# Hybrid transformer layer: windowed and forgetting attention, then squared-ReLU MLP

A Trainium2 kernel in Tile, and a series of changes to it. Each change is traced through the code, then its result is given.

For its projections and MLP products, the kernel splits each fp32 operand into a float32r high part and a float32r remainder, and sums three TensorE products per block in PSUM. A first projection fills `q0`, `wa1_tile` fills `q3` and the gate inputs `z`, and `qknorm` normalises the heads in place. `heads_a` runs the windowed heads tile by tile; each `scores_a` appends a mark, and `fill` pops waiting work, such as the projections for the second attention and the output products, from the front of `fillers`. The MLP then forms seven block products per level (`up`, `down`), with PSUM tiles drawn by `bank` from eight tags. Tiles come from tagged pools; reads and writes are ordered by tracked dependencies in code order, and `tc.issue_after` adds placement edges on one engine.

## The inputs

The reference program's inputs, by name, type and shape:

~~~text
x: float32 [1, 1024, 1024]
attn_norm_g: float32 [1024]
w_in: float32 [1024, 2312]
b_forget: float32 [8]
q_norm_a: float32 [64]
k_norm_a: float32 [64]
sink_logits: float32 [8]
q_norm_b: float32 [64]
k_norm_b: float32 [64]
w_out: float32 [1024, 1024]
mlp_norm_g: float32 [1024]
w_up: float32 [1024, 4096]
w_down: float32 [4096, 1024]
~~~

## The kernel

This version passes the check below. Parts that the changes do not touch are left out, as marked.

~~~python
import math
from contextlib import ExitStack, nullcontext
import concourse.bass as bass
import concourse.tile as tile
from concourse import mybir
from concourse._compat import with_exitstack
F32 = mybir.dt.float32
F32R = mybir.dt.float32r
BF16 = mybir.dt.bfloat16
AF = mybir.ActivationFunctionType
ALU = mybir.AluOpType
AX = mybir.AxisListType
PSUM = bass.MemoryType.PSUM
P = 128
D = 1024
S = 1024
KT = D // P
NT = S // P
HD = 64
NH = 8
FF = 4096
NF = FF // P
NJ = NF // 2
EPS = 1e-6
WN = 392
WL = 416
NW = 7
NWARM = 7
HPO = 8000
HPA = 5000
NU = 4
NS = 4
DEPTH = 2
LAST_CS = (slice(0, 256), slice(256, 512))
LAST = (6, 7, 0, 1, 2, 3, 4, 5)
ORDER_B = (0, 2, 1, 3)
ORDER_END = (1, 3, 0, 2)
PACE = (
# ... lines 39 to 44 left out
SPLITS = ((0, 4), (0, 7), (1, 1), (1, 4), (1, 6), (2, 5), (3, 3))
BIG = 1e30
@with_exitstack
def hybrid_layer(
    ctx: ExitStack,
    tc: tile.TileContext,
    xT: bass.AP,
    x: bass.AP,
    vecs: bass.AP,
    w_a0: bass.AP,
    w_a1: bass.AP,
    w_b: bass.AP,
    w_o: bass.AP,
    w_u: bass.AP,
    w_d: bass.AP,
    yT: bass.AP,
):
    nc = tc.nc
    def mm(out, lhsT, rhs, start, stop):
        return nc.tensor.matmul(out, lhsT, rhs, start=start, stop=stop)
    def split(hi, lo, src, hi_eng, lo_eng):
        if hi_eng is nc.scalar:
            hi_eng.copy(hi, src)
        else:
            hi_eng.tensor_copy(hi, src)
        return lo_eng.tensor_tensor(out=lo, in0=src, in1=hi.bitcast(F32), op=ALU.subtract)
    def rsqrt(pool, out, t, shape, tag):
        r0 = pool.tile(shape, F32, tag=tag + "r0", name="r0")
        u = pool.tile(shape, F32, tag=tag + "u", name="u")
        nc.scalar.activation(r0, t, AF.Ln)
        nc.scalar.activation(r0, r0, AF.Exp, scale=-0.5)
        nc.vector.tensor_tensor(out=u, in0=r0, in1=r0, op=ALU.mult)
        nc.vector.tensor_tensor(out=u, in0=u, in1=t, op=ALU.mult)
        nc.vector.tensor_scalar(
            out=u, in0=u, scalar1=-0.5, scalar2=1.5, op0=ALU.mult, op1=ALU.add
        )
        nc.vector.tensor_tensor(out=out, in0=r0, in1=u, op=ALU.mult)
    cp = ctx.enter_context(tc.tile_pool(name="cp", bufs=1))
    ident = cp.tile([P, P], F32, name="ident")
    nc.gpsimd.memset(ident, 0.0)
    nc.gpsimd.affine_select(
        out=ident, in_=ident, pattern=[[-1, P]], compare_op=ALU.not_equal,
        fill=1.0, base=0, channel_multiplier=1,
    )
    ones1 = cp.tile([P, 1], F32, name="ones1")
    nc.vector.memset(ones1, 1.0)
    vt = cp.tile([P, 68], F32, name="vt")
# ... lines 92 to 94 left out
    nsnk = cp.tile([P, NH], F32, name="nsnk")
    gqk = cp.tile([P, 2], F32, name="gqk")
    def small_vectors():
        nc.vector.tensor_scalar_mul(nsnk, snk, -1.0)
        for i in range(2):
            nc.vector.tensor_tensor(
                out=gqk[:, i : i + 1], in0=vec[:, 2 * i : 2 * i + 1],
                in1=vec[:, 2 * i + 1 : 2 * i + 2], op=ALU.mult,
            )
        nc.vector.tensor_scalar_mul(gqk, gqk, -0.25 / math.sqrt(HD))
    rstd = cp.tile([P, NT], F32, name="rstd")
    ep2 = cp.tile([P, NT], F32, name="ep2")
    rqk = cp.tile([P, NT, 6], F32, name="rqk")
# ... lines 108 to 114 left out
    nm_a, dn_a = (cp.tile([P, NH, NT], F32, name=name) for name in ("nm_a", "dn_a"))
    dn_b = [cp.tile([P, 2, NT], F32, name=f"dn_b{i}") for i in range(2)]
    o = {"zl": ctx.enter_context(
        tc.tile_pool(name="zl", bufs=1, side="left", reuse_waits="tile")
    )}
    def slot(tag, name, shape, dt=F32, pool=None):
        pool = o[pool or ("zx" if tag == "w6" else "zw" if tag[0] == "w" else "zl")]
        return pool.tile([P] + shape, dt, tag=tag, name=name, bufs=1)
    X = [
# ... lines 124 to 126 left out
    def x_part(j, k, rows):
        c, r0 = divmod(rows.start, 512)
        return X[c][k // 2][:, j, k % 2, r0 : r0 + rows.stop - rows.start]
    st_in = ExitStack()
    wp = st_in.enter_context(tc.tile_pool(name="wp", bufs=1, side="left"))
    at = ExitStack()
    ap1 = at.enter_context(tc.tile_pool(name="ap1", bufs=1, side="right"))
    ap2 = at.enter_context(tc.tile_pool(name="ap2", bufs=1, side="right"))
    ap3 = at.enter_context(tc.tile_pool(name="ap3", bufs=1, side="right"))
    qk_t = lambda name: ap1.tile([P, NT, 384], F32, tag="qk", name=name, bufs=2)
    def w_tiles(n):
        w = wp.tile([P, 2 * WL], F32R, tag="w", name="w", bufs=8)
        wr = wp.tile([P, WN], F32, tag="wr", name="wr", bufs=3)
        lo = 384 if n == 384 else 400
        return wr, w[:, :n], w[:, lo : lo + n]
    st0 = ExitStack()
    ps0 = st0.enter_context(tc.tile_pool(name="ps0", bufs=1, space=PSUM))
    qps = [ps0.tile([P, 512], F32, name=f"qps{t}") for t in range(NT)]
    warm = ap2.tile([P, 512], BF16, tag="u", name="warm", bufs=NU)
# ... lines 146 to 149 left out
    for k in range(KT):
        xr = ap2.tile([P, S], F32, tag="s", name="xr", bufs=NS)
# ... lines 152 to 154 left out
        if k == 0:
            nc.sync.dma_start(wr[:, :385], w_a0[:, k, :])
        for i, cs in enumerate(pieces):
            eng = nc.scalar if k == 0 and i == 0 else nc.sync
            eng.dma_start(xr[:, cs], xT[k * P : (k + 1) * P, cs])
            if k and i == 0:
                nc.sync.dma_start(wr[:, :385], w_a0[:, k, :])
        if k == 0:
            nc.scalar.preload_act_table_set("natural_log_exp_and_others")
        if k == 2:
            nc.scalar.dma_start(vt[:, :28], vecs)
        split(wh, wl, wr[:, :384], nc.vector, nc.gpsimd if k else nc.vector)
        for cs in pieces:
            hi, lo = (x_part(j, k, cs) for j in range(2))
            nc.scalar.activation(hi, xr[:, cs], AF.Copy, scale=ga)
            last_x = nc.vector.scalar_tensor_tensor(
                out=lo, in0=xr[:, cs], scalar=ga,
                in1=hi.bitcast(F32), op0=ALU.mult, op1=ALU.subtract,
            )
        if k == 2:
            small_vectors()
        passes = ((0, wh), (0, wl), (1, wh))
        order = (
            [(t, j) for j in range(3) for t in range(NT)] if k == 0
            else [(t, j) for t in (range(NT) if k < KT - 1 else LAST) for j in range(3)]
        )
        for t, j in order:
            part_, w_ = passes[j]
            mm(
                qps[t][:, :384], x_part(part_, k, slice(t * P, (t + 1) * P)), w_,
                k == 0 and j == 0, k == KT - 1 and j == 2,
            )
    q0 = qk_t("q0")
    for t in LAST:
        eng = (nc.vector.tensor_copy, nc.scalar.copy)[t % 2]
        eng(q0[:, t, :], qps[t][:, :384])
    st0.close()
    psa = ExitStack()
    pa = psa.enter_context(tc.tile_pool(name="pa", bufs=1, space=PSUM, reuse_waits="tile"))
    psd = ExitStack()
    pd = psd.enter_context(tc.tile_pool(name="pd", bufs=2, space=PSUM, reuse_waits="tile"))
    copied, squared = [], []
    def load_w(src, n):
        his, los = [], []
        for k in range(KT):
            wr, wh, wl = w_tiles(n)
            nc.sync.dma_start(wr[:, :n], src[:, k, :])
            with ExitStack() as behind:
                for ins in (copied[-1], squared[-1]) if copied and k > 2 else ():
                    behind.enter_context(tc.issue_after(ins))
                behind.enter_context(tc.high_priority(offset=HPO))
                split(wh, wl, wr[:, :n], nc.scalar, nc.gpsimd)
            his.append(wh)
            los.append(wl)
        return his, los
    middle = []
    def proj(w, n, t):
        his, los = w
        ps = pd.tile([P, 512], F32, tag="pd", name="ps")
        tsl = slice(t * P, (t + 1) * P)
        for k in range(KT):
            hi, lo = (x_part(j, k, tsl) for j in range(2))
            mm(ps[:, :n], hi, his[k], k == 0, False)
            mm(ps[:, :n], hi, los[k], False, False)
            pe = mm(ps[:, :n], lo, his[k], False, k == KT - 1)
            if k == KT // 2:
                middle.append(pe.ins)
        return ps
    def qknorm(x, nh, tlo, thi, r=None):
        n = thi - tlo
        w = nh * HD
        ss, r0, u = (
            ap3.tile([P, 16], F32, tag=tag, name=tag, bufs=2)[:, : n * nh]
            for tag in ("ss", "sr0", "su")
        )
        m = n // 2
        for i in range(2):
            sq = ap2.tile([P, 512], F32, tag="sq", name="sq", bufs=1)[:, : m * w]
            xv = x[:, tlo + i * m : tlo + (i + 1) * m, :w]
            square = nc.gpsimd.tensor_tensor(
                out=sq.rearrange("p (t c) -> p t c", t=m), in0=xv, in1=xv, op=ALU.mult
            )
            if i == 0:
                squared.append(square.ins)
            nc.vector.tensor_reduce(
                out=ss[:, i * m * nh : (i + 1) * m * nh],
                in_=sq.rearrange("p (g d) -> p g d", d=HD), axis=AX.X, op=ALU.add,
            )
        th = lambda a: a.rearrange("p (t h) -> p t h", h=nh)
        nc.vector.scalar_tensor_tensor(
            out=th(ss), in0=th(ss), scalar=1.0 / HD,
            in1=ep2[:, tlo:thi].unsqueeze(2).to_broadcast([P, n, nh]),
            op0=ALU.mult, op1=ALU.add,
        )
        nc.scalar.activation(r0, ss, AF.Ln)
        nc.scalar.activation(r0, r0, AF.Exp, scale=-0.5)
        nc.vector.tensor_tensor(out=u, in0=r0, in1=r0, op=ALU.mult)
        nc.vector.tensor_tensor(out=u, in0=u, in1=ss, op=ALU.mult)
        na = nh + (2 if r is not None else 0)
        if r is None:
            rv = ap3.tile([P, 16], F32, tag="r", name="r", bufs=2)[:, : n * nh]
# ... lines 256 to 258 left out
        nc.vector.scalar_tensor_tensor(
            out=rv[:, :, :nh], in0=th(u), scalar=3.0, in1=th(r0),
            op0=ALU.subtract, op1=ALU.mult,
        )
        for t in range(n):
            xt = x[:, tlo + t, : na * HD].rearrange("p (h d) -> p h d", d=HD)
            nc.gpsimd.tensor_tensor(
                out=xt, in0=xt, in1=rv[:, t].unsqueeze(2).to_broadcast([P, na, HD]), op=ALU.mult
            )
    def split_v(src, name):
        v = ap1.tile([P, NT, P], F32R, tag="v", name=name, bufs=2)
        nc.vector.tensor_copy(v[:, :, :HD], src)
        nc.gpsimd.tensor_tensor(
            out=v[:, :, HD:], in0=src, in1=v[:, :, :HD].bitcast(F32), op=ALU.subtract
        )
        return v
    def q_split(hi, lo, src, gain):
        nc.scalar.activation(hi, src, AF.Copy, scale=gain)
        nc.vector.scalar_tensor_tensor(
            out=lo, in0=src, scalar=gain, in1=hi.bitcast(F32), op0=ALU.mult, op1=ALU.subtract
        )
    def turn(x, col, w, c, name):
        pt = pa.tile([P, 512], F32, tag="tr", name=name, bufs=3)
        for j in range(4):
            nc.tensor.transpose(
                pt[:w, j * P : (j + 1) * P], x[:, 4 * c + j, col : col + w], ident
            )
        return pt
    marks = []
    def paced():
        return tc.issue_after(marks[-1]) if marks else nullcontext()
    qa, va = {}, []
    rows_of = [slice(h * HD, (h + 1) * HD) for h in range(2)]
    def tiles_q_a(g, c):
        for j in range(2):
            qa[g, j, c] = ap2.tile([P, 2, 512], F32R, tag="q1", name=f"q1a{g}{j}", bufs=4)
    def make_q_a(g, c, j):
        x, col = (((q0, 0), (q3, 0)), ((q3, P), (q3, 2 * P)))[g][j]
        q1 = qa[g, j, c]
        pt = turn(x, col, P, c, "ptq")
        for h in range(2):
            r, ro = rows_of[h], rows_of[1 - h]
            q_split(q1[r, h, :], q1[ro, h, :], pt[r, :], gqk[r, 0:1])
    def make_q_b(x, p):
        q1 = [ap2.tile([P, S], F32R, tag="q1", name=f"q1b{p}{h}", bufs=4) for h in range(2)]
        for c in range(2):
            cs = slice(c * 512, (c + 1) * 512)
            pt = turn(x, 0, P, c, "ptq")
            for h in range(2):
                r, ro = rows_of[h], rows_of[1 - h]
                q_split(q1[h][r, cs], q1[h][ro, cs], pt[r, :], gqk[r, 1:2])
        return q1
    k2_of = [ap2.tile([P, S], F32R, name=f"k2z{i}") for i in range(2)]
    def k_split(k1, i, src, cs, both):
        r, ro = rows_of[i], rows_of[1 - i]
        nc.scalar.copy(k1[r, cs], src)
        nc.scalar.copy(k1[ro, cs], src)
        for rr in (r, ro) if both else (r,):
            nc.vector.tensor_tensor(
                out=k2_of[i][rr, cs], in0=src, in1=k1[r, cs].bitcast(F32), op=ALU.subtract
            )
    k1a = {}
    def make_k_a(x, col, c):
        cs = slice(c * 512, (c + 1) * 512)
        pt = turn(x, col, P, c, "ptk")
        for g in range(2):
            if c == 0:
                k1a[g] = ap2.tile([P, S], F32R, tag="k1", name=f"k1a{g}", bufs=2)
            k_split(k1a[g], g, pt[rows_of[g], :], cs, True)
    def make_k_b(x, col, p, h):
        k1 = ap2.tile([P, S], F32R, tag="k1", name=f"k1b{p}{h}", bufs=2)
        if p == 0:
            nc.gpsimd.memset(k2_of[h][rows_of[1 - h], :].bitcast(F32), 0.0)
        for c in range(2):
            cs = slice(c * 512, (c + 1) * 512)
            pt = turn(x, col + h * HD, HD, c, "ptk")
            k_split(k1, h, pt[:HD, :], cs, False)
        return k1
    def evict_pt(pt, cols):
        hi = ap2.tile([P, 512], F32R, tag="pth", name="pth", bufs=3)
        lo = ap2.tile([P, 512], F32R, tag="ptl", name="ptl", bufs=3)
        nc.scalar.copy(hi[:, cols], pt[:, cols])
        nc.vector.tensor_tensor(
            out=lo[:, cols], in0=pt[:, cols], in1=hi[:, cols].bitcast(F32), op=ALU.subtract
        )
        return hi, lo
    wa1 = load_w(w_a1, 392)
    rt = cp.tile([P, NT], F32, name="rt")
    for t in range(NT):
        xq = ap2.tile([P, S], F32, tag="s", name="xq", bufs=NS)
        nc.sync.dma_start(xq, x[t * P : (t + 1) * P, :])
        nc.scalar.activation(xq, xq, AF.Square, accum_out=rt[:, t : t + 1])
    nc.vector.tensor_scalar(
        out=rt, in0=rt, scalar1=1.0 / D, scalar2=EPS, op0=ALU.mult, op1=ALU.add
    )
    rsqrt(cp, rstd, rt, [P, NT], "rx")
    nc.vector.tensor_scalar_mul(ep2, rt, EPS)
    nc.vector.tensor_copy(rqk[:, :, 4:], rstd.unsqueeze(2).to_broadcast([P, NT, 2]))
    q3 = qk_t("q3")
    z = ap2.tile([P, NH, NT], F32, tag="zes", name="z", bufs=1)
    for t in range(0, NT, 4):
        qknorm(q0, 4, t, t + 4, rqk)
    ab = [ap2.tile([P, 4, 256], F32, tag="bias", name=f"ab{g}", bufs=2) for g in range(2)]
    dist = ap2.tile([P, 256], F32, tag="mt", name="dist", bufs=2)
    nc.gpsimd.iota(
        dist, pattern=[[-1, 256]], base=P, channel_multiplier=1,
        allow_small_or_imprecise_dtypes=True,
    )
    nc.gpsimd.affine_select(
        out=dist, in_=dist, pattern=[[-1, 256]], compare_op=ALU.is_ge, fill=BIG,
        base=P, channel_multiplier=1,
    )
    nc.gpsimd.affine_select(
        out=dist, in_=dist, pattern=[[1, 256]], compare_op=ALU.is_ge, fill=BIG,
        base=-1, channel_multiplier=-1,
    )
    with tc.issue_after(last_x.ins):
        for h in range(NH):
            nc.vector.tensor_scalar_mul(ab[h // 4][:, h % 4, :], dist, 2.0 ** -(h + 1))
    before = cp.tile([NH * NT, NH, NT], F32, name="before")
# ... lines 379 to 383 left out
    ):
# ... lines 385 to 387 left out
        )
    def wa1_tile(t):
        with paced():
            ps = proj(wa1, 392, t)
        with tc.high_priority(offset=HPA):
            copied.append(nc.scalar.copy(q3[:, t, :], ps[:, :384]).ins)
            nc.scalar.activation(
                z[:, :, t], ps[:, 384:392], AF.Copy, scale=rstd[:, t : t + 1]
            )
            if t % 2:
                qknorm(q3, 6, t - 1, t + 1)
    def forget_gates():
# ... lines 400 to 403 left out
        zt = ap2.tile([P, 4, NT * NH], F32, tag="sq", name="zt", bufs=1)
# ... lines 405 to 421 left out
        pt = pa.tile([P, 512], F32, tag="tr", name="ptf", bufs=3)
        nc.tensor.transpose(pt[: NH * NT, :P], zt[:, 3], ident)
        cum = ap2.tile([P, 256], F32, tag="mt", name="cum", bufs=2)[: NH * NT, :P]
        nc.vector.tensor_tensor_scan(
            out=cum, data0=ones1[: NH * NT].to_broadcast([NH * NT, P]),
            data1=pt[: NH * NT, :P], initial=0.0, op0=ALU.mult, op1=ALU.add,
        )
        off = pa.tile([P, 512], F32, tag="tr", name="off", bufs=3)
        mm(
            off[: NH * NT, 0:1], before.rearrange("p h t -> p (h t)"),
            cum[:, P - 1 : P], True, True,
        )
        offs = ap3.tile([NH * NT, 1], F32, name="offs")
# ... lines 435 to 437 left out
        )
        nc.sync.dma_start(c_d.rearrange("h (t q) -> (h t) q", q=P), cum)
    def start_a():
        for c in range(2):
            tiles_q_a(0, c)
        for t in range(2):
            wa1_tile(t)
        for c in range(2):
            wa1_tile(2 + c)
            with tc.issue_after(middle[-1]):
                prep(make_k_a, q0, P, c)
            prep(make_q_a, 0, c, 0)
        for g in range(2):
            va.append(split_v(q0[:, :, 256 + g * HD : 256 + (g + 1) * HD], f"va{g}"))
        prep(make_q_a, 0, 0, 1)
        for t in range(4, NT):
            wa1_tile(t)
        prep(make_q_a, 0, 1, 1)
    def scores_a(g, i):
        lo = 0 if i else P
        kr = slice(max(i - 1, 0) * P, max(i - 1, 0) * P + 256)
        pts = [
            ap2.tile([P, 2, 256], F32, tag=("u", "s")[j], name=f"sa{j}", bufs=(NU, NS)[j])
            for j in range(2)
        ]
        nm, dn = (a[:, 4 * g : 4 * g + 4, i] for a in (nm_a, dn_a))
        for h in range(2):
            sp = pa.tile([P, 2, 256], F32, tag="sc", name="sp", bufs=2)
            for j in range(2):
                qs = qa[g, j, i // 4][:, h, (i % 4) * P : (i % 4 + 1) * P]
                mm(sp[:, j, :], qs, k1a[g][:, kr], True, False)
                pe = mm(sp[:, j, :], qs, k2_of[g][:, kr], False, True)
            for j in range(2):
                hh = 2 * j + h
                n = 256 - lo
                nc.vector.tensor_tensor_reduce(
                    out=pts[j][:, h, lo:], in0=sp[:, j, :n], in1=ab[g][:, hh, lo:],
                    scale=1.0, scalar=nsnk[:, 4 * g + hh : 4 * g + hh + 1],
                    op0=ALU.add, op1=ALU.min, accum_out=nm[:, hh : hh + 1],
                )
        for hh in range(4):
            pr = pts[hh // 2][:, hh % 2, lo:]
            nc.scalar.activation(
                pr, pr, AF.Exp, scale=-1.0, bias=nm[:, hh : hh + 1],
                accum_out=dn[:, hh : hh + 1],
            )
        marks.append(pe.ins)
        return pts
    def mix_a(pts, g, i):
        pv = pa.tile([P, 512], F32, tag="pv", name="pv", bufs=1)
        kbs = ([i - 1] if i else []) + [i]
        for n, kb in enumerate(kbs):
            tp = pa.tile([P, 512], F32, tag="tr", name="tpa", bufs=3)
# ... lines 491 to 498 left out
        tmp = ap2.tile([P, 512], F32, tag="mixr", name="tmp", bufs=2)[:HD]
        nc.scalar.copy(tmp, pv[HD:, :])
        mt = ap2.tile([P, 2, P], F32, tag="mt", name="mta", bufs=2)
# ... lines 502 to 509 left out
    def inverse_to(first, dn, n):
        pt = pa.tile([P, 512], F32, tag="tr", name="ptn", bufs=3)
        nc.tensor.transpose(pt[: n * NT, :P], dn.rearrange("p h t -> p (h t)"), ident)
        rd = ap2.tile([P, 256], F32, tag="mt", name="rd", bufs=2)[: NH * NT, :P]
        nc.vector.reciprocal(rd[: n * NT], pt[: n * NT, :P])
        nc.sync.dma_start(
            rd_d[first : first + n].rearrange("h (t q) -> (h t) q", q=P), rd[: n * NT]
        )
    def inverse_a():
        es = ap2.tile([P, NH, NT], F32, tag="zes", name="es", bufs=1)
        nc.vector.tensor_tensor(
            out=es, in0=nm_a, in1=snk.unsqueeze(2).to_broadcast([P, NH, NT]), op=ALU.add
        )
        nc.scalar.activation(es, es, AF.Exp)
        nc.vector.tensor_tensor(out=dn_a, in0=dn_a, in1=es, op=ALU.add)
        inverse_to(0, dn_a, NH)
    def split_mix(e):
        got = {}
        def load():
            for c in range(2):
                cs = slice(c * 512, (c + 1) * 512)
                m, q = got[c] = [
                    ap2.tile([P, 512], dt, tag=n, name=n, bufs=2)
# ... lines 533 to 539 left out
        def make(c):
            m, q = got[c]
            lo = ap2.tile([P, 512], F32R, tag="mixs", name="mixs", bufs=1)
            with tc.issue_after(mixed[-1]):
                nc.vector.tensor_tensor(out=m, in0=m, in1=q.bitcast(F32), op=ALU.mult)
            split(q, lo, m, nc.scalar, nc.gpsimd)
            for part_, t in enumerate((q, lo)):
                nc.sync.dma_start(
                    mixs_d[e][part_][:, c * 512 : (c + 1) * 512], t.bitcast(F32)
                )
        return [load, lambda: make(0), lambda: make(1)]
    mixed = []
    def project_b(p):
        got = {}
        def tile_t(t):
            if t == 0:
                got["w"] = load_w(w_b[p], 384)
                qkb[p] = qk_t(f"qkb{p}")
            qk = qkb[p]
            with paced():
                ps = proj(got["w"], 384, t)
            with tc.high_priority(offset=HPO):
                copied.append(nc.scalar.copy(qk[:, t, :], ps[:, :384]).ins)
            if t % 4 == 3:
                with tc.high_priority(offset=HPA):
                    qknorm(qk, 4, t - 3, t + 1, rqk)
        return [lambda t=t: tile_t(t) for t in range(NT)]
    heads = {}
    def prep_q(p):
        heads[p, "q"] = make_q_b(qkb[p], p)
    def prep_k(p, h):
        heads[p, "k1", h] = make_k_b(qkb[p], P, p, h)
        if h == 0:
            load_c(p, 0)
    def load_c(p, h):
        cb = heads[p, "cb", h] = ap2.tile([P, S], F32, tag="bias", name=f"cb{p}{h}", bufs=2)
        nc.sync.dma_start(cb, c_d[2 * p + h].partition_broadcast(P))
    def prep_v(p, h):
        c0 = 256 + h * HD
        heads[p, "v", h] = split_v(qkb[p][:, :, c0 : c0 + HD], f"vb{p}{h}")
    def scores_b(p, qp, h):
        q1, k1, k2, cb = heads[p, "q"][h], heads[p, "k1", h], k2_of[h], heads[p, "cb", h]
        probs = []
        for i in (2 * qp, 2 * qp + 1):
            nk = (i + 1) * P
            pr = ap2.tile(
# ... lines 586 to 588 left out
            nm = ap3.tile([P, 4], F32, tag="nm", name="nmb", bufs=4)
            dn = ap3.tile([P, 4], F32, tag="dn", name="dnb", bufs=4)
            qs = q1[:, i * P : (i + 1) * P]
            for c in range((nk + 511) // 512):
# ... lines 593 to 595 left out
                sp = pa.tile([P, 512], F32, tag="sc", name="spb", bufs=2)
# ... lines 597 to 599 left out
                if (c + 1) * 512 >= nk:
                    cm = ap2.tile([P, 512], F32, tag="cm", name="cm", bufs=1)[:, :n]
# ... lines 602 to 629 left out
    def mix_b(probs, p, qp, h):
        r = slice(h * HD, (h + 1) * HD)
        if not pv_b:
            pv_b.append(pa.tile([P, 512], F32, tag="pv", name="pvb", bufs=1))
        half = (len(mixed) % 2) * 256
        pv = pv_b[0][:, half : half + 256]
        for b in range(qp + 1):
            tp = pa.tile([P, 512], F32, tag="tr", name="tpb", bufs=3)
# ... lines 638 to 657 left out
        mt = ap2.tile([P, 256], F32, tag="mt", name="mtb", bufs=2)
# ... lines 659 to 671 left out
    pend = []
    def prep(f, *a):
        with tc.high_priority(offset=HPA):
            return f(*a)
    def drain(n):
        while len(pend) > n:
            prep(pend.pop(0))
    def unit(score, mix):
        got = prep(score)
        pend.append(lambda: mix(got))
        drain(DEPTH)
    fillers = []
    def fill(rest=False):
        while fillers and (rest or fillers[0][0] <= len(marks)):
            fillers.pop(0)[1]()
    def ahead(p, u):
        if p > 3:
            return
        if u == 4:
            prep(prep_q, p)
        if u == 5:
            prep(prep_k, p, 0)
        if u == 6:
            prep(prep_v, p, 0)
        if u == 7:
            prep(prep_k, p, 1)
    def heads_a(g):
        for i in range(NT):
            unit(lambda: scores_a(g, i), lambda got, i=i: mix_a(got, g, i))
            if g:
                ahead(0, i)
            if (g, i) == (0, 5):
                forget_gates()
            if (g, i) in ((0, 4), (1, 0)):
                tiles_q_a(1, g)
                for j in range(2):
                    prep(make_q_a, 1, g, j)
            fill()
# ... lines 710 to 732 left out
    def out_start():
        st_in.close()
        psd.close()
        o["zw"] = ctx.enter_context(
            tc.tile_pool(name="zw", bufs=1, side="left", reuse_waits="tile")
        )
        o["pm0"] = pda.enter_context(
            tc.tile_pool(name="pm0", bufs=1, space=PSUM, reuse_waits="tile")
        )
        mix_tiles(7)
        load_mix(3)
    MIX = {7: "m0", 0: "m1", 1: "m2", 2: "m3", 3: "r1", 4: "r0", 5: "m4", 6: "m1"}
    def mix_tiles(e):
        m = mixt[e] = slot(MIX[e], f"mix{e}", [2, S], F32R)
        mh[e], ml[e] = m[:, 0, :], m[:, 1, :]
    def load_mix(e):
        mix_tiles(e)
        return nc.sync.dma_start(mixt[e].bitcast(F32), mixs_d[e].rearrange("c p s -> p c s"))
    WOS = ("w5", "w0", "w6", "w1", "w5", "w0", "w6")
    nout = [0]
    def out_weights(dt, e0):
        i = nout[0] = nout[0] + 1
        wr = o["zw"].tile([P, 4, P], F32, tag="wor", name="wor", bufs=2)
        nc.sync.dma_start(wr, w_o[dt][:, e0 : e0 + 4, :])
        w = slot(WOS[i - 10] if i > 9 else f"w{i % 2}", "wos", [2, 4, P], F32R)
        split(w[:, 0], w[:, 1], wr, nc.scalar, nc.gpsimd)
        return w[:, 0], w[:, 1]
    first = []
    def first_weights():
        nout[0] += 1
        wr = ap2.tile([P, 4, P], F32, tag="mixr", name="wor", bufs=2)
        nc.sync.dma_start(wr, w_o[0][:, 0:4, :])
        w = slot("m4", "wos", [2, 4, P], F32R)
        split(w[:, 0], w[:, 1], wr, nc.scalar, nc.gpsimd)
        first.append((w[:, 0], w[:, 1]))
    def out_products(ps, w, es):
        wh, wl = w
        for e in es:
            j = e % 4
            for c in range(2):
                cs = slice(c * 512, (c + 1) * 512)
                mm(ps[c], wh[:, j, :], mh[e][:, cs], j == 0, False)
                mm(ps[c], wh[:, j, :], ml[e][:, cs], False, False)
            for c in range(2):
                cs = slice(c * 512, (c + 1) * 512)
                mm(ps[c], wl[:, j, :], mh[e][:, cs], False, j == 3)
    def first_banks():
        return [o["pm0"].tile([P, 512], F32, tag=f"m{c}", name=f"po{c}") for c in range(2)]
    def out_first(dt):
        xt = slot(f"w{2 + dt % 2}", "xt", [S])
        ld = nc.sync.dma_start(xt, xT[dt * P : (dt + 1) * P, :])
        w = out_weights(dt, 0) if dt else first.pop()
        if dt == 2:
            with tc.issue_after(ld.ins):
                load_mix(4)
        ps = first_banks()
        with paced():
            out_products(ps, w, range(4))
        t = slot("w4", "pc", [S])
        for c in range(2):
            cs = slice(c * 512, (c + 1) * 512)
            nc.scalar.copy(t[:, cs], ps[c])
            nc.gpsimd.tensor_tensor(out=xt[:, cs], in0=xt[:, cs], in1=t[:, cs], op=ALU.add)
        nc.sync.dma_start(part_d[dt], xt)
    for p in range(4):
        for t, f in enumerate(project_b(p)):
            fillers.append((PACE[8 * p + t], f))
            if p == 3 and t == 5:
                fillers += [(0, first_weights), (0, lambda: load_mix(0))]
            if p == 3 and t == 6:
                fillers += [(0, lambda: load_mix(1)), (0, lambda: load_mix(2))]
    fillers.append((0, out_start))
    fillers += [(PACE[32 + dt], lambda dt=dt: out_first(dt)) for dt in range(KT)]
    start_a()
    heads_a(0)
# ... lines 808 to 813 left out
    for dt in (0, 4):
        ps = first_banks() if dt == 0 else [
            pa.tile([P, 512], F32, tag="sc", name=f"po{c}", bufs=2) for c in range(2)
        ]
        ahead_of.append((dt, ps, out_weights(dt, 4)))
    def beside(n, mark, *es):
        _, ps, w = ahead_of[n]
        with tc.issue_after(mark):
            out_products(ps, w, es)
    beside(0, marks[-1], 4, 5)
# ... lines 824 to 832 left out
    o["zx"] = ctx.enter_context(
        tc.tile_pool(name="zx", bufs=1, side="left", reuse_waits="tile")
    )
    o["zr"] = ctx.enter_context(
        tc.tile_pool(name="zr", bufs=1, side="right", reuse_waits="tile")
    )
    UP = (1, 2, 3, 6, 7, 5, 4)
# ... lines 840 to 843 left out
    rr = o["zr"].tile([P, S], F32, name="rr")
    left, right = slice(0, 512), slice(512, 1024)
    part = {}
    def h_split(n, t, src, gain):
        hi, lo = bh[n][:, t, :], bl[n][:, t, :]
        part["cast"] = nc.scalar.activation(hi, src, AF.Copy, scale=gain)
        nc.vector.scalar_tensor_tensor(
            out=lo, in0=src, scalar=gain, in1=hi.bitcast(F32), op0=ALU.mult, op1=ALU.subtract
        )
# ... lines 853 to 884 left out
    def sum_splits(ts, t, which):
        for i, n in which:
            split(bh[n][:, t], bl[n][:, t], ts[:, i], nc.scalar, nc.vector)
    raws, up_loads, up_sums = {}, {}, {}
    def up_load(j):
        raws[j] = slot({0: "m3", 1: "m2"}.get(j, f"r{j % 2}"), "wur", [2, KT, P])
        for i in range(2):
            up_loads[j] = nc.sync.dma_start(raws[j][:, i], w_u[j + i * NJ])
    def minus(out, a, b, eng=nc.vector):
        eng.tensor_tensor(out=out, in0=a, in1=b, op=ALU.subtract)
    def plus(out, a, b, eng=nc.vector):
        eng.tensor_tensor(out=out, in0=a, in1=b, op=ALU.add)
    def up_sum(j):
        raw = raws.pop(j)
        s = slot("m5" if j % 2 == 0 else "m4" if j > 1 else "r1", "wus", [4, 4, P])
        a11, a12, a21, a22 = raw[:, 0, :4], raw[:, 0, 4:], raw[:, 1, :4], raw[:, 1, 4:]
        plus(s[:, 0], a21, a22)
        minus(s[:, 1], s[:, 0], a11)
        minus(s[:, 2], a11, a21)
        minus(s[:, 3], a12, s[:, 1])
        return {1: a11, 2: a12, 3: s[:, 3], 4: a22, 5: s[:, 0], 6: s[:, 1], 7: s[:, 2]}
    nw = [0]
    def w_slot(name, shape, dt=F32):
        nw[0] += 1
        return slot(f"w{(1, 5, 0, 6, 3, 4, 2)[(nw[0] - 1) % NW]}", name, shape, dt)
    def up_weights(n, src):
        w = w_slot("wu", [2, 4, P], F32R)
        split(w[:, 0], w[:, 1], src, nc.scalar, nc.vector if n in (2, 6, 5) else nc.gpsimd)
        return w
# ... lines 914 to 921 left out
    pm = ctx.enter_context(tc.tile_pool(name="pm", bufs=1, space=PSUM, reuse_waits="tile"))
    nbank = [0]
    def bank(name):
        nbank[0] += 1
        return pm.tile([P, 512], F32, tag=f"m{nbank[0] % 8}", name=name, bufs=1)
# ... lines 927 to 938 left out
    def up_products(n, w, ps):
        for k in range(4):
            mm(ps, w[:, 0, k], bh[n][:, k], k == 0, False)
            mm(ps, w[:, 0, k], bl[n][:, k], False, False)
            mm(ps, w[:, 1, k], bh[n][:, k], False, k == 3)
# ... lines 944 to 981 left out
    def up_end(j, b):
        nc.scalar.activation(b, b, AF.Relu)
        nc.scalar.activation(b, b, AF.Square)
        t = slot("m3", "ht", [4, 512])
        b11, b21, b22, b12 = (b[:, i] for i in range(4))
        minus(t[:, 0], b11, b12)
        plus(t[:, 1], b22, t[:, 0])
        minus(t[:, 2], b22, b12)
        minus(t[:, 3], b21, t[:, 1])
        nc.sync.dma_start(hid_d[0:3, j].rearrange("n p c -> p n c"), b[:, :3])
        nc.sync.dma_start(hid_d[3:7, j].rearrange("n p c -> p n c"), t)
    HID = {1: 0, 2: 1, 3: 2, 5: 3, 6: 4, 7: 5, 4: 6}
    tmp = lambda name, n: o["zr"].tile([P, n], F32, tag="tmp", name=name, bufs=1)
    def square_of(dt):
        for cs in (left, right):
            t = rr[:, cs] if dt == 0 else tmp("sq", 512)
            with tc.issue_after(up_loads[dt + 2].ins):
                nc.sync.dma_start(t, h_d[dt][:, cs])
            nc.scalar.activation(t, t, AF.Square)
            if dt:
                plus(rr[:, cs], rr[:, cs], t)
    def mean_square():
        ones = tmp("ones", P)
        nc.vector.memset(ones, 1.0)
        for c in range(2):
            cs = slice(c * 512, (c + 1) * 512)
            pr = bank("pms")
            mm(pr, ones, rr[:, cs], True, True)
            nc.vector.tensor_scalar(
                out=rr[:, cs], in0=pr, scalar1=1.0 / D, scalar2=EPS, op0=ALU.mult, op1=ALU.add
            )
            nc.vector.reciprocal(rr[:, cs], rr[:, cs])
    G = 4
    NG = NJ // G
    PHASES = (
# ... lines 1017 to 1021 left out
    STEPS = [(f, g) for f in range(len(PHASES)) for g in range(NG)]
    SETS = (("r0", "m0"), ("r1", "m4"), ("m1", "m2"))
    FIRST = (("r0", "m0"), ("c10", "c11"), ("r1", "m4"), ("c12", "c13"))
    NC = 10
    blocks, banks = {}, {}
    ncs, nset = [0], [0, 0]
    queued = []
    def queue(out, in_):
        with tc.issue_after(queued[-1].ins) if queued else nullcontext():
            queued.append(nc.sync.dma_start(out, in_))
    def down_slots(i):
        for name in PHASES[STEPS[i][0]][1]:
            blocks[i, name] = slot(f"c{ncs[0] % NC}", "wd" + name, [G, 512], F32, "zr")
            ncs[0] += 1
    def down_load(i, name, js):
        n, m = int(name[1]) - 1, int(name[2]) - 1
        r0 = (STEPS[i][1] * G + m * NJ) * P
        queue(
            blocks[i, name][:, js],
            w_d[r0 + js.start * P : r0 + js.stop * P, n * 512 : (n + 1) * 512].rearrange(
                "(j p) d -> p j d", p=P
            ),
        )
    def down_set():
        i = nset[0]
        nset[0] += 1
        return [
            slot(tag, name, [2, 2, 512], F32R, "zr" if tag[0] == "c" else None)
            for tag, name in zip(FIRST[i] if i < len(FIRST) else SETS[i % 3], ("hx", "wx"))
        ]
    def down(i):
# ... lines 1053 to 1060 left out
        for ci in range(2):
# ... lines 1062 to 1064 left out
            for n, name in zip(products, names) if i == 0 else [(n, None) for n in products]:
                if name:
                    down_load(0, name, c)
                raws[n] = w_slot("hr", [2, 512])
                j0 = g * G + 2 * ci
                queue(raws[n], hid_d[HID[n], j0 : j0 + 2].rearrange("j p c -> p j c"))
            if ci and i + 1 < len(STEPS):
                down_slots(i + 1)
                for name in PHASES[STEPS[i + 1][0]][1]:
                    down_load(i + 1, name, slice(0, G))
            if f == 0:
                minus(q["a21"], q["a11"], q["a21"])
                src = {1: q["a11"], 7: q["a21"]}
            elif f == 1:
                plus(q["a22"], q["a21"], q["a22"])
                minus(q["a11"], q["a22"], q["a11"])
                minus(q["a12"], q["a12"], q["a11"])
                src = {6: q["a11"], 3: q["a12"]}
            elif f == 2:
                plus(q["a21"], q["a21"], q["a22"])
                src = {4: q["a22"], 5: q["a21"]}
            else:
                src = {2: q["a12"]}
            for n in products:
                ps = banks[n]
                raw = raws[n]
                x, w = down_set()
                split(x[:, 0], x[:, 1], raw, nc.scalar, nc.vector)
                own = n != products[0] or len(products) == 1
                split(w[:, 0], w[:, 1], src[n], nc.scalar, nc.vector if own else nc.gpsimd)
                for d in range(4):
                    ds_ = slice(d * P, (d + 1) * P)
                    for cs in LAST_CS if (n, g, ci, d) == (2, NG - 1, 1, 3) else (slice(0, 512),):
                        for k in range(2):
                            first = g + ci + k == 0
                            end = (g, ci, k) == (NG - 1, 1, 1) and cs.stop == 512
                            mm(ps[d][:, cs], w[:, 0, k, ds_], x[:, 0, k, cs], first, False)
                            mm(ps[d][:, cs], w[:, 0, k, ds_], x[:, 1, k, cs], False, False)
                            mm(ps[d][:, cs], w[:, 1, k, ds_], x[:, 0, k, cs], False, end)
                if (g, ci) == (NG - 1, 1):
                    finish(n, ps)
    sums = {}
    def sum_of(name, i):
        t = sums[name] = slot(f"c{NC + i}", name, [4, 512], F32, "zr")
        return t
    def h_add(c, dt, cs):
        nset[1] += 1
        h = slot(*(("m3", "hy", [4, 512]), ("m5", "hy", [4, 512]))[nset[1] % 2])
        nc.sync.dma_start(h, h_d[dt : dt + 4, :, cs].rearrange("t p s -> p t s"))
        r = rr[:, cs].unsqueeze(1).to_broadcast([P, 2, 512])
        for d in (slice(0, 2), slice(2, 4)):
            nc.vector.tensor_tensor(out=c[:, d], in0=c[:, d], in1=r, op=ALU.mult)
            plus(c[:, d], c[:, d], h[:, d])
    def h_sum(c, dt, cs):
        h_add(c, dt, cs)
        nc.sync.dma_start(
            yT[dt * P : (dt + 4) * P, cs].rearrange("(t p) s -> p t s", p=P), c
        )
    late = []
    def finish(n, ps):
        if n in (1, 7):
            t = sum_of(f"m{n}", n == 7)
        elif n == 6:
            t = sum_of("m16", 2)
        elif n == 4:
            t = sum_of("c21", 3)
        for d in range(4):
            if n in (1, 7):
                (nc.scalar.copy if n == 1 else nc.vector.tensor_copy)(t[:, d], ps[d])
            elif n == 6:
                plus(t[:, d], ps[d], sums["m1"][:, d])
            elif n == 3:
                m7 = sums["m7"][:, d]
                plus(m7, m7, sums["m16"][:, d])
                plus(sums["m16"][:, d], ps[d], sums["m16"][:, d])
            elif n == 4:
                plus(t[:, d], ps[d], sums["m7"][:, d])
            elif n == 5:
                for name in ("m16", "m7"):
                    minus(sums[name][:, d], sums[name][:, d], ps[d])
            else:
                for cs in LAST_CS if d == 3 else (left,):
                    y, p_ = sums["m1"][:, d, cs], ps[d][:, cs]
                    nc.vector.tensor_tensor(out=p_, in0=p_, in1=rr[:, cs], op=ALU.mult)
                    plus(y, p_, y)
                    nc.sync.dma_start(yT[d * P : (d + 1) * P, cs], y)
        if n == 5:
            late.extend([("c21", 4, left), ("m7", 4, right), ("m16", 0, right)])
        elif n == 3:
            h_add(sums["m1"], 0, left)
    for j in range(NJ):
        end = up(j)
        if j < NJ - 1:
            end()
        if 1 <= j <= KT:
            square_of(j - 1)
        if j == KT + 1:
            mean_square()
    for i in range(len(STEPS)):
        down(i)
        if STEPS[i][0] == len(PHASES) - 1 and late:
            name, dt, cs = late.pop(0)
            h_sum(sums[name], dt, cs)
        if i == 0:
            end()
_INS = ["xT", "x", "vecs", "w_a0", "w_a1", "w_b", "w_o", "w_u", "w_d"]
def _layout(x, attn_norm_g, w_in, b_forget, q_norm_a, k_norm_a, sink_logits,
            q_norm_b, k_norm_b, w_out, mlp_norm_g, w_up, w_down):
    import numpy as np
    c = np.ascontiguousarray
    rows = lambda w: w.reshape(KT, P, -1).transpose(1, 0, 2)
    cols = lambda g: np.asarray(g).reshape(KT, P).T
    two = lambda g: np.concatenate([g, g]).reshape(P, 1)
    rep = lambda g: np.broadcast_to(np.asarray(g).reshape(1, NH), (P, NH))
    w_in = np.asarray(w_in)
    qa = w_in[:, :512]
# ... lines 1181 to 1202 left out
def kernel(**inputs):
# ... lines 1204 to 1211 left out
    for name in _INS:
        a = laid[name]
        arrays[f"in_{name}_dram"] = a
        args.append(
            nc.dram_tensor(f"in_{name}_dram", a.shape, mybir.dt.from_np(a.dtype), kind="ExternalInput").ap()
        )
    args.append(nc.dram_tensor("out_0_dram", (D, S), F32, kind="ExternalOutput").ap())
# ... lines 1219 to 1224 left out
~~~

## The check

Each version is built for the chip and then run in the instruction-level simulator with its race detector on. The run must end, and the outputs must be finite and agree with the reference within bounds. A version can fail by a data race (a PSUM bank conflict among them), a semaphore race, a deadlock, NaN or inf, wrong values, a read of memory that it has not written, or a refusal by the build. The simulator fills memory that was never written with NaN and refuses most reads of bytes that still belong to an earlier tile. Tile gives a tile its slot at its first write; tiles of one tag take their slots in the order in which the code first writes them, while other ready work may be reordered; a deadlock over slots is found when the kernel is built.

## Change 1, to the kernel above

~~~diff
--- before.py
+++ after.py
@@ -1025,7 +1025,22 @@
     NC = 10
     blocks, banks = {}, {}
     ncs, nset = [0], [0, 0]
-    queued = []
+    queued, both = [], []
+    def last_step(ps):
+        ps.append(bank("pd4"))
+        whole_, left_, right_ = slice(0, 512), slice(0, 256), slice(256, 512)
+        for d, out, cs in (
+            (0, ps[0], whole_), (1, ps[1], whole_), (2, ps[2], whole_),
+            (3, ps[3][:, left_], left_), (3, ps[4][:, left_], right_),
+        ):
+            ds_ = slice(d * P, (d + 1) * P)
+            for n, (x, w) in enumerate(both):
+                for k in range(2):
+                    first = cs is right_ and n + k == 0
+                    end = n + k == 2
+                    mm(out, w[:, 0, k, ds_], x[:, 0, k, cs], first, False)
+                    mm(out, w[:, 0, k, ds_], x[:, 1, k, cs], False, False)
+                    mm(out, w[:, 1, k, ds_], x[:, 0, k, cs], False, end)
     def queue(out, in_):
         with tc.issue_after(queued[-1].ins) if queued else nullcontext():
             queued.append(nc.sync.dma_start(out, in_))
@@ -1092,15 +1107,20 @@
                 split(x[:, 0], x[:, 1], raw, nc.scalar, nc.vector)
                 own = n != products[0] or len(products) == 1
                 split(w[:, 0], w[:, 1], src[n], nc.scalar, nc.vector if own else nc.gpsimd)
+                if (n, g) == (2, NG - 1):
+                    both.append((x, w))
+                    if ci == 1:
+                        last_step(ps)
+                        finish(n, ps)
+                    continue
                 for d in range(4):
                     ds_ = slice(d * P, (d + 1) * P)
-                    for cs in LAST_CS if (n, g, ci, d) == (2, NG - 1, 1, 3) else (slice(0, 512),):
-                        for k in range(2):
-                            first = g + ci + k == 0
-                            end = (g, ci, k) == (NG - 1, 1, 1) and cs.stop == 512
-                            mm(ps[d][:, cs], w[:, 0, k, ds_], x[:, 0, k, cs], first, False)
-                            mm(ps[d][:, cs], w[:, 0, k, ds_], x[:, 1, k, cs], False, False)
-                            mm(ps[d][:, cs], w[:, 1, k, ds_], x[:, 0, k, cs], False, end)
+                    for k in range(2):
+                        first = g + ci + k == 0
+                        end = (g, ci, k) == (NG - 1, 1, 1)
+                        mm(ps[d], w[:, 0, k, ds_], x[:, 0, k], first, False)
+                        mm(ps[d], w[:, 0, k, ds_], x[:, 1, k], False, False)
+                        mm(ps[d], w[:, 1, k, ds_], x[:, 0, k], False, end)
                 if (g, ci) == (NG - 1, 1):
                     finish(n, ps)
     sums = {}
@@ -1143,11 +1163,16 @@
                 for name in ("m16", "m7"):
                     minus(sums[name][:, d], sums[name][:, d], ps[d])
             else:
-                for cs in LAST_CS if d == 3 else (left,):
-                    y, p_ = sums["m1"][:, d, cs], ps[d][:, cs]
+                half = slice(256, 512)
+                pieces = [(ps[d], left)] + ([(ps[4][:, :256], half)] if d == 3 else [])
+                for p_, cs in pieces:
+                    y = sums["m1"][:, d, cs]
                     nc.vector.tensor_tensor(out=p_, in0=p_, in1=rr[:, cs], op=ALU.mult)
                     plus(y, p_, y)
-                    nc.sync.dma_start(yT[d * P : (d + 1) * P, cs], y)
+                    out = cs if d < 3 or cs is half else slice(0, 256)
+                    nc.sync.dma_start(
+                        yT[d * P : (d + 1) * P, out], sums["m1"][:, d, out]
+                    )
         if n == 5:
             late.extend([("c21", 4, left), ("m7", 4, right), ("m16", 0, right)])
         elif n == 3:
~~~

The change defers the final group's product-2 matmuls into last_step, which runs both ci halves together and accumulates the right half of block d=3 in a new bank pd4 that finish adds separately. Two things are to be checked: whether the slot that bank("pd4") takes is free of its earlier tile by then, and whether columns 256 to 511 of that block reach yT with every partial sum counted once.

`bank` draws tag `m{nbank[0] % 8}` with `bufs=1`, so "pd4" follows the tile drawn eight calls earlier. The last phase has `src = {2: q["a12"]}`, so product 2 is alone there and holds four tiles. Every other product reaches `finish(n, ps)` in an earlier phase, which reads all four of its tiles. The release rests only on earlier instructions, and none of them needs pd4. The two pairs in `both` also coexist: consecutive `down_set()` calls take disjoint tags from `SETS[i % 3]`.

For d = 3, steps g = 0 to 2 add 12 blocks into all 512 columns of `ps[3]`. `last_step` adds the other four to its columns 0 to 255 and, for columns 256 to 511, to `ps[4][:, left_]`. In `last_step`, only pd4 gets `first`; the Trainium skill's PSUM page says a start clears bits in its own 2 KiB bank, so `ps[3]` keeps accumulating.

`finish` adds `ps[3]` over `left`, then `ps[4][:, :256]` over `half`, each times `rr`. That is 12 + 4 = 16 blocks, and `half` is stored after both additions.

Verdict: it passes the check.

Result: the version passed the check.

## Change 2, to the kernel above

~~~diff
--- before.py
+++ after.py
@@ -62,11 +62,10 @@
     nc = tc.nc
     def mm(out, lhsT, rhs, start, stop):
         return nc.tensor.matmul(out, lhsT, rhs, start=start, stop=stop)
+    split_casts = []
     def split(hi, lo, src, hi_eng, lo_eng):
-        if hi_eng is nc.scalar:
-            hi_eng.copy(hi, src)
-        else:
-            hi_eng.tensor_copy(hi, src)
+        cast = (hi_eng.copy if hi_eng is nc.scalar else hi_eng.tensor_copy)(hi, src)
+        split_casts[:] = [cast.ins]
         return lo_eng.tensor_tensor(out=lo, in0=src, in1=hi.bitcast(F32), op=ALU.subtract)
     def rsqrt(pool, out, t, shape, tag):
         r0 = pool.tile(shape, F32, tag=tag + "r0", name="r0")
@@ -184,16 +183,7 @@
                 qps[t][:, :384], x_part(part_, k, slice(t * P, (t + 1) * P)), w_,
                 k == 0 and j == 0, k == KT - 1 and j == 2,
             )
-    q0 = qk_t("q0")
-    for t in LAST:
-        eng = (nc.vector.tensor_copy, nc.scalar.copy)[t % 2]
-        eng(q0[:, t, :], qps[t][:, :384])
-    st0.close()
-    psa = ExitStack()
-    pa = psa.enter_context(tc.tile_pool(name="pa", bufs=1, space=PSUM, reuse_waits="tile"))
-    psd = ExitStack()
-    pd = psd.enter_context(tc.tile_pool(name="pd", bufs=2, space=PSUM, reuse_waits="tile"))
-    copied, squared = [], []
+    copied, squared, split_of = [], [], []
     def load_w(src, n):
         his, los = [], []
         for k in range(KT):
@@ -203,10 +193,23 @@
                 for ins in (copied[-1], squared[-1]) if copied and k > 2 else ():
                     behind.enter_context(tc.issue_after(ins))
                 behind.enter_context(tc.high_priority(offset=HPO))
-                split(wh, wl, wr[:, :n], nc.scalar, nc.gpsimd)
+                low = split(wh, wl, wr[:, :n], nc.scalar, nc.gpsimd)
+            split_of[:] = [split_casts[0], low.ins]
             his.append(wh)
             los.append(wl)
         return his, los
+    wa1 = load_w(w_a1, 392)
+    last_a1 = list(split_of)
+    q0 = qk_t("q0")
+    for t in LAST:
+        eng = (nc.vector.tensor_copy, nc.scalar.copy)[t % 2]
+        with tc.issue_after(last_a1[0]) if t in (1, 3, 5) else nullcontext():
+            eng(q0[:, t, :], qps[t][:, :384])
+    st0.close()
+    psa = ExitStack()
+    pa = psa.enter_context(tc.tile_pool(name="pa", bufs=1, space=PSUM, reuse_waits="tile"))
+    psd = ExitStack()
+    pd = psd.enter_context(tc.tile_pool(name="pd", bufs=2, space=PSUM, reuse_waits="tile"))
     middle = []
     def proj(w, n, t):
         his, los = w
@@ -231,9 +234,10 @@
         for i in range(2):
             sq = ap2.tile([P, 512], F32, tag="sq", name="sq", bufs=1)[:, : m * w]
             xv = x[:, tlo + i * m : tlo + (i + 1) * m, :w]
-            square = nc.gpsimd.tensor_tensor(
-                out=sq.rearrange("p (t c) -> p t c", t=m), in0=xv, in1=xv, op=ALU.mult
-            )
+            with tc.issue_after(last_a1[1]) if not squared else nullcontext():
+                square = nc.gpsimd.tensor_tensor(
+                    out=sq.rearrange("p (t c) -> p t c", t=m), in0=xv, in1=xv, op=ALU.mult
+                )
             if i == 0:
                 squared.append(square.ins)
             nc.vector.tensor_reduce(
@@ -342,7 +346,6 @@
             out=lo[:, cols], in0=pt[:, cols], in1=hi[:, cols].bitcast(F32), op=ALU.subtract
         )
         return hi, lo
-    wa1 = load_w(w_a1, 392)
     rt = cp.tile([P, NT], F32, name="rt")
     for t in range(NT):
         xq = ap2.tile([P, S], F32, tag="s", name="xq", bufs=NS)
@@ -450,7 +453,7 @@
         for g in range(2):
             va.append(split_v(q0[:, :, 256 + g * HD : 256 + (g + 1) * HD], f"va{g}"))
         prep(make_q_a, 0, 0, 1)
-        for t in range(4, NT):
+        for t in range(4, NT - 1):
             wa1_tile(t)
         prep(make_q_a, 0, 1, 1)
     def scores_a(g, i):
@@ -794,6 +797,7 @@
             nc.scalar.copy(t[:, cs], ps[c])
             nc.gpsimd.tensor_tensor(out=xt[:, cs], in0=xt[:, cs], in1=t[:, cs], op=ALU.add)
         nc.sync.dma_start(part_d[dt], xt)
+    fillers.append((1, lambda: wa1_tile(NT - 1)))
     for p in range(4):
         for t, f in enumerate(project_b(p)):
             fillers.append((PACE[8 * p + t], f))
~~~

The change loads w_a1 before q0 is evicted, orders some copies and the first square behind that load, and moves wa1_tile(NT - 1) from start_a into fillers. Two things are to be checked: whether every row of q3 that make_q_a(0, 1, 1) transposes is written before it is read, and whether the w slots pass from the first projection to w_a1 without a circular wait.

`make_q_a(0, 1, 1)` selects `(q3, 0)`, and `turn` transposes `x[:, 4 * c + j, col : col + w]` for j = 0 to 3: with c = 1, `q3[:, 4]` to `q3[:, 7]`. `start_a` now runs `for t in range(4, NT - 1)`, so only tiles 0 to 6 of `q3` are written by then. `wa1_tile(7)` sits in `fillers` with threshold 1, and `fill` pops it after `scores_a(0, 0)` has appended the first mark.

The transpose of `q3[:, 7]` therefore precedes `wa1_tile(7)`, its only writer, in the code and has no write to wait for. `q3` opens the second of the two "qk" slots, so those bytes are unwritten. Columns 384 to 511 of `ptq` become NaN, and `q_split` reads them through `pt[r, :]`. `q3[:, 6]` is also transposed before `qknorm(q3, 6, 6, 8)`, but its values are finite, so the NaN is met first.

The w slots hold. The eight tiles of w_a1 wait for matmuls of the first projection, which are written earlier, and `copied` is empty, so no edge leads back.

Verdict: it produces NaN or inf.

Result: the version produced NaN or inf.

~~~text
NonfiniteError: ptq_889 has 8192 nan elements, 25%
~~~

## Change 3, to the kernel above

This one passes the check and is taken as given; later changes start from it.

~~~diff
--- before.py
+++ after.py
@@ -62,11 +62,10 @@
     nc = tc.nc
     def mm(out, lhsT, rhs, start, stop):
         return nc.tensor.matmul(out, lhsT, rhs, start=start, stop=stop)
+    split_casts = []
     def split(hi, lo, src, hi_eng, lo_eng):
-        if hi_eng is nc.scalar:
-            hi_eng.copy(hi, src)
-        else:
-            hi_eng.tensor_copy(hi, src)
+        cast = (hi_eng.copy if hi_eng is nc.scalar else hi_eng.tensor_copy)(hi, src)
+        split_casts[:] = [cast.ins]
         return lo_eng.tensor_tensor(out=lo, in0=src, in1=hi.bitcast(F32), op=ALU.subtract)
     def rsqrt(pool, out, t, shape, tag):
         r0 = pool.tile(shape, F32, tag=tag + "r0", name="r0")
@@ -184,16 +183,7 @@
                 qps[t][:, :384], x_part(part_, k, slice(t * P, (t + 1) * P)), w_,
                 k == 0 and j == 0, k == KT - 1 and j == 2,
             )
-    q0 = qk_t("q0")
-    for t in LAST:
-        eng = (nc.vector.tensor_copy, nc.scalar.copy)[t % 2]
-        eng(q0[:, t, :], qps[t][:, :384])
-    st0.close()
-    psa = ExitStack()
-    pa = psa.enter_context(tc.tile_pool(name="pa", bufs=1, space=PSUM, reuse_waits="tile"))
-    psd = ExitStack()
-    pd = psd.enter_context(tc.tile_pool(name="pd", bufs=2, space=PSUM, reuse_waits="tile"))
-    copied, squared = [], []
+    copied, squared, split_of = [], [], []
     def load_w(src, n):
         his, los = [], []
         for k in range(KT):
@@ -203,10 +193,23 @@
                 for ins in (copied[-1], squared[-1]) if copied and k > 2 else ():
                     behind.enter_context(tc.issue_after(ins))
                 behind.enter_context(tc.high_priority(offset=HPO))
-                split(wh, wl, wr[:, :n], nc.scalar, nc.gpsimd)
+                low = split(wh, wl, wr[:, :n], nc.scalar, nc.gpsimd)
+            split_of[:] = [split_casts[0], low.ins]
             his.append(wh)
             los.append(wl)
         return his, los
+    wa1 = load_w(w_a1, 392)
+    last_a1 = list(split_of)
+    q0 = qk_t("q0")
+    for t in LAST:
+        eng = (nc.vector.tensor_copy, nc.scalar.copy)[t % 2]
+        with tc.issue_after(last_a1[0]) if t in (1, 3, 5) else nullcontext():
+            eng(q0[:, t, :], qps[t][:, :384])
+    st0.close()
+    psa = ExitStack()
+    pa = psa.enter_context(tc.tile_pool(name="pa", bufs=1, space=PSUM, reuse_waits="tile"))
+    psd = ExitStack()
+    pd = psd.enter_context(tc.tile_pool(name="pd", bufs=2, space=PSUM, reuse_waits="tile"))
     middle = []
     def proj(w, n, t):
         his, los = w
@@ -231,9 +234,10 @@
         for i in range(2):
             sq = ap2.tile([P, 512], F32, tag="sq", name="sq", bufs=1)[:, : m * w]
             xv = x[:, tlo + i * m : tlo + (i + 1) * m, :w]
-            square = nc.gpsimd.tensor_tensor(
-                out=sq.rearrange("p (t c) -> p t c", t=m), in0=xv, in1=xv, op=ALU.mult
-            )
+            with tc.issue_after(last_a1[1]) if not squared else nullcontext():
+                square = nc.gpsimd.tensor_tensor(
+                    out=sq.rearrange("p (t c) -> p t c", t=m), in0=xv, in1=xv, op=ALU.mult
+                )
             if i == 0:
                 squared.append(square.ins)
             nc.vector.tensor_reduce(
@@ -342,7 +346,6 @@
             out=lo[:, cols], in0=pt[:, cols], in1=hi[:, cols].bitcast(F32), op=ALU.subtract
         )
         return hi, lo
-    wa1 = load_w(w_a1, 392)
     rt = cp.tile([P, NT], F32, name="rt")
     for t in range(NT):
         xq = ap2.tile([P, S], F32, tag="s", name="xq", bufs=NS)
@@ -450,9 +453,8 @@
         for g in range(2):
             va.append(split_v(q0[:, :, 256 + g * HD : 256 + (g + 1) * HD], f"va{g}"))
         prep(make_q_a, 0, 0, 1)
-        for t in range(4, NT):
+        for t in range(4, NT - 1):
             wa1_tile(t)
-        prep(make_q_a, 0, 1, 1)
     def scores_a(g, i):
         lo = 0 if i else P
         kr = slice(max(i - 1, 0) * P, max(i - 1, 0) * P + 256)
@@ -794,6 +796,7 @@
             nc.scalar.copy(t[:, cs], ps[c])
             nc.gpsimd.tensor_tensor(out=xt[:, cs], in0=xt[:, cs], in1=t[:, cs], op=ALU.add)
         nc.sync.dma_start(part_d[dt], xt)
+    fillers += [(1, lambda: wa1_tile(NT - 1)), (1, lambda: prep(make_q_a, 0, 1, 1))]
     for p in range(4):
         for t, f in enumerate(project_b(p)):
             fillers.append((PACE[8 * p + t], f))
~~~

## Change 4, on top of change 3

~~~diff
--- before.py
+++ after.py
@@ -346,6 +346,7 @@
             out=lo[:, cols], in0=pt[:, cols], in1=hi[:, cols].bitcast(F32), op=ALU.subtract
         )
         return hi, lo
+    wa1 = load_w(w_a1, 392)
     rt = cp.tile([P, NT], F32, name="rt")
     for t in range(NT):
         xq = ap2.tile([P, S], F32, tag="s", name="xq", bufs=NS)
~~~

The change calls load_w(w_a1, 392) a second time after evict_pt and rebinds wa1 to the new tiles, while last_a1 still names instructions of the first load. Two things are to be checked: whether each w and wr slot is released by the first load before the second writes it, and whether the issue_after edges on last_a1 form no cycle with the second load's slot waits.

Both loads draw from `tag="w"` with `bufs=8` and `tag="wr"` with `bufs=3`. The first load's w tiles are touched only by `split`: a scalar copy writes the high part, and a gpsimd subtraction reads it and writes the low part. No matmul reads them, since `wa1` is rebound before `start_a()` and `wa1_tile` looks the name up when called. Their slots are free once copy and subtraction end. Each wr tile waits for the copy and subtraction of the tile three loads back. The second load splits the same `w_a1`, so `proj` gets equal values.

`last_a1 = list(split_of)` is a copy, so it keeps the first load's k = 7 cast and subtraction when `split_of[:]` is overwritten. Behind them stand the q0 copies for t = 1, 3, 5 and the first square. That cast needs its wr load and a slot left by first-projection matmuls or by an earlier tile of the same load; the subtraction needs that cast. Neither needs the second load or q0. `copied` is still empty, so `if copied and k > 2` adds no edge, and every wait points backward.

Verdict: it passes the check.

Result: the version passed the check.
